# A change to a kernel

A Trainium2 kernel in Tile for eight cores. Each change is traced through the code before it is run; then its result is given, and at the end why.

## The inputs

From the reference program:

~~~python
D_MODEL = 2048
BATCH = 1
SEQ = 512
DEPTH = 1
CHUNK = 64
PLE_DIM = 256
D_MIX = D_MODEL
RET_WIDTH = D_MIX // 2
DIFF_WIDTH = D_MIX - RET_WIDTH
RET_HEADS = 8
RET_DV = RET_WIDTH // RET_HEADS
RET_DK = RET_DV // 2
DIFF_HEADS = 8
DIFF_DV = DIFF_WIDTH // DIFF_HEADS
DIFF_DH = DIFF_DV // 2
Q_BLOCK = 128
ROPE_BASE = 10000.0
EPS = 1e-6
RET_Q_COLS = RET_HEADS * RET_DK
RET_K_COLS = RET_HEADS * RET_DK
RET_V_COLS = RET_WIDTH
RET_G_COLS = RET_WIDTH
DIFF_Q_COLS = DIFF_HEADS * 2 * DIFF_DH
DIFF_K_COLS = DIFF_HEADS * 2 * DIFF_DH
DIFF_V_COLS = DIFF_WIDTH
DIFF_G_COLS = DIFF_WIDTH
D_IN = RET_Q_COLS + RET_K_COLS + RET_V_COLS + RET_G_COLS + DIFF_Q_COLS + DIFF_K_COLS + DIFF_V_COLS + DIFF_G_COLS
kernel_name = 'hybrid_retention_diffattn_layer'
F32 = jnp.float32
_first_inputs = setup_float32
_narrow_inputs = setup_float32
~~~

The reference program's inputs, by name, type and shape, before any split over the cores:

~~~text
x: bfloat16 [1, 512, 2048]
p: bfloat16 [1, 1, 512, 256]
attn_norm: bfloat16 [1, 2048]
w_in: bfloat16 [1, 2048, 7168]
ret_gn: bfloat16 [1, 1024]
diff_qn: bfloat16 [1, 64]
diff_kn: bfloat16 [1, 64]
diff_lq1: bfloat16 [1, 64]
diff_lk1: bfloat16 [1, 64]
diff_lq2: bfloat16 [1, 64]
diff_lk2: bfloat16 [1, 64]
diff_subln: bfloat16 [1, 128]
w_out: bfloat16 [1, 2048, 2048]
ple_norm: bfloat16 [1, 2048]
w_ple_gate: bfloat16 [1, 2048, 2048]
w_ple_proj: bfloat16 [1, 256, 2048]
~~~

## The kernel

This version passes the check below.

~~~python
import math
import numpy as np
import ml_dtypes
import concourse.bass as bass
from concourse import mybir
F32 = mybir.dt.float32
BF = mybir.dt.bfloat16
AF = mybir.ActivationFunctionType
OP = mybir.AluOpType
AX = mybir.AxisListType
P = 128
S = 512
D = 2048
NT = S // P
NK = D // P
EPS = 1e-6
LAM_INIT = 0.8 - 0.6 * math.exp(-0.3 * 0)
NEG = -1.0e30
GROUPS = [list(range(8))]
def input_shard_spec():
    return {}
def _rope_pack():
    selq = np.zeros((128, 128), np.float32)
    rotq = np.zeros((128, 128), np.float32)
    selk = np.zeros((128, 128), np.float32)
    rotk = np.zeros((128, 128), np.float32)
    for a in range(64):
        selq[a, a] = 1.0
        selk[64 + a, a] = 1.0
    for a in range(32):
        rotq[a + 32, a] = -1.0
        rotq[a, a + 32] = 1.0
        rotk[64 + a + 32, a] = -1.0
        rotk[64 + a, a + 32] = 1.0
    inv_freq = 10000.0 ** (-np.arange(32, dtype=np.float64) / 32)
    ang = np.arange(S, dtype=np.float64)[None, :] * inv_freq[:, None]
    cos = np.tile(np.cos(ang), (4, 1)).astype(np.float32)
    sin = np.tile(np.sin(ang), (4, 1)).astype(np.float32)
    pack = np.concatenate([selq, rotq, selk, rotk, cos, sin], axis=1)
    return pack.astype(ml_dtypes.bfloat16)
def _decay_pack():
    out = np.zeros((8, 128, 512), np.float64)
    j = np.arange(128)[:, None]
    i = np.arange(512)[None, :]
    dist = np.abs(i - j)
    keep = (j // 64) <= (i // 64)
    for h in range(8):
        lg = np.log1p(-np.exp2(-5.0 - h))
        out[h] = np.where(keep, np.exp(dist * lg), 0.0) * (64.0 ** -0.5)
    return out.astype(np.float32).astype(ml_dtypes.bfloat16)
I32 = mybir.dt.int32
KAPPA = 2.0 ** -40
SS_MAX = 2.0 ** 48
LAM_MAX = 2.0 ** 52
EXP_MAX = 88.0
def _rsqrt(nc, pool, x, n, tag):
    sh = pool.tile([P, n], I32, name=tag + "s")
    nc.vector.tensor_scalar(sh[:], x.bitcast(I32), 1, None, OP.logical_shift_right)
    y = pool.tile([P, n], F32, name=tag + "y")
    nc.vector.tensor_scalar(y[:].bitcast(I32), sh[:], -1.0, 1597463007.0, OP.mult, OP.add)
    t = pool.tile([P, n], F32, name=tag + "t")
    for _ in range(2):
        nc.vector.tensor_tensor(t[:], x, y[:], OP.mult)
        nc.vector.scalar_tensor_tensor(t[:], t[:], -0.5, y[:], OP.mult, OP.mult)
        nc.vector.scalar_tensor_tensor(y[:], t[:], 1.5, y[:], OP.add, OP.mult)
    return y
class _Fill:
    def __init__(self):
        self.queue = []
        self.done = 0
    def add(self, gen):
        self.queue.append(gen)
    def to(self, cycles):
        while self.done < cycles and self.queue:
            try:
                self.done += next(self.queue[0])
            except StopIteration:
                self.queue.pop(0)
def kernel(tc, ins, outs):
    nc = tc.nc
    out = outs[0][0]
    x = ins["x"][0]
    w_in = ins["w_in"][0]
    w_out = ins["w_out"][0]
    w_g = ins["w_ple_gate"][0]
    w_p = ins["w_ple_proj"][0]
    p_in = ins["p"][0, 0]
    rope_d = nc.inline_tensor(_rope_pack(), name="krope")
    ident_d = nc.inline_tensor(np.eye(128, dtype=np.float32).astype(ml_dtypes.bfloat16), name="kident")
    decay_d = nc.inline_tensor(_decay_pack(), name="kdecay")
    def after(inst, earlier):
        tc.add_manual_dep(inst.ins, earlier.ins.name,
                          mybir.DependencyInfo(mybir.DependencyClass.NoSync, mybir.DependencyReason.DATA),
                          reason="issue order")
        return inst
    from contextlib import ExitStack
    with ExitStack() as es:
        cp = es.enter_context(tc.sbuf_pool(name="const", bufs=1))
        wk = es.enter_context(tc.sbuf_pool(name="work", bufs=2))
        acc = es.enter_context(tc.psum_pool(name="acc", bufs=4))
        scp = es.enter_context(tc.psum_pool(name="scp", bufs=4))
        mall = [cp.tile([P, 8, 2, P], BF, name=f"mall{t}") for t in range(NT)]
        hall = [cp.tile([P, 8, 129], I32, name=f"hall{t}") for t in range(NT)]
        oall = [cp.tile([P, 8, 256], BF, name=f"oall{t}") for t in range(NT)]
        cc = es.enter_context(tc.collective(
            replica_groups=GROUPS, shared_outs=[t_[:] for t_ in (*mall, *hall, *oall)], sems=12))
        ident = cp.tile([P, P], BF, name="ident")
        nc.scalar.dma_start(out=ident[:], in_=ident_d[:, :])
        vecs = cp.tile([22, P], BF, name="vecs")
        nc.scalar.dma_start(out=vecs[0:16, :], in_=ins["attn_norm"][0].rearrange("(k p) -> k p", p=P))
        groups = [(0, 2), (2, 2), (4, 4), (8, 4), (12, 4)]
        xs_t, w1_t = [], []
        for gi, (k0, nk) in enumerate(groups):
            xs_t.append(cp.tile([P, NT, nk * P], BF, name=f"xin{gi}"))
            w1_t.append(cp.tile([P, nk, 3, P], BF, name=f"w1_{gi}"))
        def load_x(gi):
            k0, nk = groups[gi]
            nc.sync.dma_start(
                out=xs_t[gi][:], in_=x[:, k0 * P:(k0 + nk) * P].rearrange("(t p) c -> p t c", p=P))
        load_x(0)
        pid = nc.sync.partition_id()
        gpid = nc.gpsimd.partition_id()
        w_seg = w_in.rearrange("(k p) (s c) -> p k s c", p=P, s=7)
        def load_w1(gi):
            k0, nk = groups[gi]
            for j in range(3):
                nc.sync.dma_start(out=w1_t[gi][:, :, j, :], in_=w_seg[:, k0:k0 + nk, 3 + j, bass.ds(pid * P, P)])
        load_w1(0)
        for gi in range(1, len(groups)):
            load_x(gi)
            load_w1(gi)
        wv = [cp.tile([P, 8, P], BF, name=f"wv{i}") for i in range(2)]
        for i in range(2):
            nc.sync.dma_start(out=wv[i][:], in_=w_seg[:, 8 * i:8 * i + 8, 1, bass.ds(pid * P, P)])
        rope = cp.tile([P, 512 + 1024], BF, name="rope")
        wqk = [cp.tile([P, 8, 2, 64], BF, name=f"wqk{i}") for i in range(2)]
        w_qk = w_in[:, 0:1024].rearrange("(k p) (s c) -> p k s c", p=P, s=2)
        for i in range(2):
            for j in range(2):
                nc.sync.dma_start(out=wqk[i][:, :, j, :], in_=w_qk[:, 8 * i:8 * i + 8, j, bass.ds(pid * 64, 64)])
        nc.sync.dma_start(out=rope[:], in_=rope_d[:, :])
        wgt = [cp.tile([P, 8, 2, P], BF, name=f"wgt{i}") for i in range(2)]
        for i in range(2):
            for j, seg in enumerate((2, 6)):
                nc.sync.dma_start(out=wgt[i][:, :, j, :], in_=w_seg[:, 8 * i:8 * i + 8, seg, bass.ds(pid * P, P)])
        wo = cp.tile([P, 2, 8, 256], BF, name="wo")
        nc.sync.dma_start(
            out=wo[:].rearrange("p a r c -> p (a r) c"),
            in_=w_out.rearrange("(q p) c -> p q c", p=P)[:, :, bass.ds(pid * 256, 256)])
        xcol = cp.tile([P, NT, 256], BF, name="xcol")
        nc.sync.dma_start(
            out=xcol[:], in_=x.rearrange("(t p) c -> p t c", p=P)[:, :, bass.ds(pid * 256, 256)])
        wpj = cp.tile([P, 2, 256], BF, name="wpj")
        nc.sync.dma_start(
            out=wpj[:], in_=w_p.rearrange("(q p) c -> p q c", p=P)[:, :, bass.ds(pid * 256, 256)])
        pin = cp.tile([P, NT, 256], BF, name="pin")
        nc.sync.dma_start(out=pin[:], in_=p_in.rearrange("(t p) c -> p t c", p=P))
        wg = cp.tile([P, NK, 256], BF, name="wg")
        nc.sync.dma_start(
            out=wg[:], in_=w_g.rearrange("(q p) c -> p q c", p=P)[:, :, bass.ds(pid * 256, 256)])
        junkw = cp.tile([P, S], BF, name="junkw")
        nc.vector.memset(junkw[:], 0.0)
        ones2 = cp.tile([P, 2], BF, name="ones2")
        nc.gpsimd.memset(ones2[:], 0.0)
        nc.gpsimd.memset(ones2[0:64, 0:1], 1.0)
        nc.gpsimd.memset(ones2[64:128, 1:2], 1.0)
        mlhs = cp.tile([P, P], BF, name="mlhs")
        nc.gpsimd.memset(mlhs[:], 0.0)
        nc.gpsimd.memset(mlhs[0:1, 0:64], 1.0)
        mrhs = cp.tile([P, 64], BF, name="mrhs")
        nc.gpsimd.memset(mrhs[:], 0.0)
        nc.gpsimd.memset(mrhs[0:1, :], NEG)
        qz = [cp.tile([P, S], BF, name=f"qz{c}") for c in range(2)]
        nc.gpsimd.memset(qz[0][64:128, :], 0.0)
        nc.gpsimd.memset(qz[1][0:64, :], 0.0)
        nc.gpsimd.dma_start(out=vecs[16:17, :], in_=ins["ret_gn"][:, bass.ds(gpid * P, P)])
        nc.gpsimd.dma_start(out=vecs[17:18, :], in_=ins["diff_subln"][:, :])
        nc.gpsimd.dma_start(
            out=vecs[18:20, :], in_=ins["ple_norm"][0, bass.ds(gpid * 256, 256)].rearrange("(k p) -> k p", p=P))
        for c in range(2):
            nc.gpsimd.dma_start(out=vecs[20:21, c * 64:(c + 1) * 64], in_=ins["diff_qn"][:, :])
            nc.gpsimd.dma_start(out=vecs[21:22, c * 64:(c + 1) * 64], in_=ins["diff_kn"][:, :])
        lq = cp.tile([P, 4, 64], BF, name="lq")
        for n, key in enumerate(["diff_lq1", "diff_lq2", "diff_lk1", "diff_lk2"]):
            nc.gpsimd.dma_start(out=lq[:, n, :], in_=ins[key][0:1, :].broadcast_to([P, 64]))
        selq = rope[:, 0:128]
        rotq = rope[:, 128:256]
        selk = rope[:, 256:384]
        rotk = rope[:, 384:512]
        cosT = rope[:, 512:1024]
        sinT = rope[:, 1024:1536]
        decay = cp.tile([P, 512], BF, name="decay")
        nc.gpsimd.dma_start(out=decay[:], in_=decay_d[bass.ds(gpid, 1), :, :].rearrange("a p c -> p (a c)"))
        warm = acc.tile([P, S], F32, name="acc")
        for _ in range(6):
            nc.tensor.matmul(warm[:], junkw[:, 0:P], junkw[:], start=True, stop=True)
        gcol = cp.tile([P, 22], F32, name="gcol")
        gps = scp.tile([P, 16], BF, name="sc")
        nc.tensor.transpose(gps[:], vecs[0:16, :], ident[0:16, 0:16])
        nc.vector.tensor_copy(gcol[:, 0:16], gps[:])
        ssp = cp.tile([P, NT, len(groups)], F32, name="ssp")
        xT = [cp.tile([P, S], BF, name=f"xT{k}") for k in range(NK)]
        a_q = acc.tile([P, S], F32, name="acc")
        a_kv = [acc.tile([P, 2, 2, P], F32, name="acc") for _ in range(2)]
        where = {k0 + kk: (gi, kk) for gi, (k0, nk) in enumerate(groups) for kk in range(nk)}
        def transpose_x(k):
            gi, kk = where[k]
            ps = scp.tile([P, S], BF, name="sc")
            for t in range(NT):
                nc.tensor.transpose(ps[:, t * P:(t + 1) * P], xs_t[gi][:, t, kk * P:(kk + 1) * P], ident[:])
            if k % 4 == 3:
                nc.scalar.activation(xT[k][:], ps[:], AF.Copy, scale=gcol[:, k:k + 1])
            else:
                nc.vector.tensor_scalar(xT[k][:], ps[:], gcol[:, k:k + 1], None, OP.mult)
            if kk == groups[gi][1] - 1:
                for t in range(NT):
                    junk = wk.tile([P, 512], BF, name="junk")
                    nc.scalar.activation(junk[:, 0:groups[gi][1] * P], xs_t[gi][:, t, :], AF.Square,
                                         accum_out=ssp[:, t, gi:gi + 1])
        def project1(k):
            gi, kk = where[k]
            w = w1_t[gi]
            nc.tensor.matmul(a_q[:], w[:, kk, 0, :], xT[k][:], start=(k == 0), stop=(k == NK - 1))
            for t in range(NT):
                nc.tensor.matmul(a_kv[t // 2][:, t % 2, :, :].rearrange("p a c -> p (a c)"),
                                 xT[k][:, t * P:(t + 1) * P],
                                 w[:, kk, 1:3, :].rearrange("p a c -> p (a c)"),
                                 start=(k == 0 and t % 2 == 0), stop=(k == NK - 1 and t % 2 == 1))
        transpose_x(0)
        transpose_x(1)
        for k in range(NK):
            if k + 2 < NK:
                transpose_x(k + 2)
            project1(k)
        gps2 = scp.tile([P, 22], BF, name="sc")
        nc.tensor.transpose(gps2[:], vecs[0:22, :], ident[0:22, 0:22])
        nc.vector.tensor_copy(gcol[:, 16:20], gps2[:, 16:20])
        nc.vector.tensor_scalar(gcol[:, 20:21], gps2[:, 20:21], 64.0 ** -0.5, None, OP.mult)
        nc.vector.tensor_copy(gcol[:, 21:22], gps2[:, 21:22])
        vtok = cp.tile([P, NT], F32, name="vtok")
        nc.vector.reduce_sum(vtok[:], ssp[:], AX.X)
        nc.vector.tensor_scalar(vtok[:], vtok[:], 1.0 / D, EPS, OP.mult, OP.add)
        rs = cp.tile([P, NT], F32, name="rs")
        nc.scalar.activation(rs[:], vtok[:], AF.Sqrt)
        nc.vector.reciprocal(rs[:], rs[:])
        rs2 = cp.tile([P, NT], F32, name="rs2")
        nc.vector.tensor_tensor(rs2[:], rs[:], rs[:], OP.mult)
        rsh = cp.tile([P, NT], F32, name="rsh")
        nc.vector.tensor_scalar(rsh[:], rs[:], 0.5, None, OP.mult)
        epsv = cp.tile([P, NT], F32, name="epsv")
        nc.vector.tensor_scalar(epsv[:], vtok[:], EPS, None, OP.mult)
        epsv64 = cp.tile([P, NT, 2], F32, name="epsv64")
        for c in range(2):
            nc.vector.tensor_scalar(epsv64[:, :, c], vtok[:], 64 * EPS, None, OP.mult)
        fill = _Fill()
        a_rv = acc.tile([P, NT, P], F32, name="acc")
        rv = cp.tile([P, NT, P], BF, name="rv")
        def proj_rv():
            for k in range(NK):
                for t in range(NT):
                    nc.tensor.matmul(a_rv[:, t, :], xT[k][:, t * P:(t + 1) * P], wv[k // 8][:, k % 8, :],
                                     start=(k == 0 and t == 0), stop=(k == NK - 1 and t == NT - 1))
                yield 512
            for t in range(NT):
                nc.scalar.activation(rv[:, t, :], a_rv[:, t, :], AF.Copy, scale=rs2[:, t:t + 1])
            yield 0
        rA = cp.tile([P, S], BF, name="rA")
        rB = cp.tile([P, S], BF, name="rB")
        def proj_rqk():
            a_r = acc.tile([P, S], F32, name="acc")
            for k in range(NK):
                nc.tensor.matmul(a_r[:], wqk[k // 8][:, k % 8, :, :].rearrange("p a c -> p (a c)"), xT[k][:],
                                 start=(k == 0), stop=(k == NK - 1))
                yield 512
            nc.vector.tensor_tensor(rA[:], a_r[:], cosT, OP.mult)
            nc.vector.tensor_tensor(rB[:], a_r[:], sinT, OP.mult)
            yield 0
        u = [cp.tile([P, 2, P], BF, name=f"u{t}") for t in range(NT)]
        def proj_g(t):
            ag = acc.tile([P, 2, P], F32, name="acc")
            for k in range(NK):
                nc.tensor.matmul(ag[:].rearrange("p a c -> p (a c)"), xT[k][:, t * P:(t + 1) * P],
                                 wgt[k // 8][:, k % 8, :, :].rearrange("p a c -> p (a c)"),
                                 start=(k == 0), stop=(k == NK - 1))
                yield 256
            th = wk.tile([P, 2, P], BF, name="th")
            nc.scalar.activation(th[:], ag[:], AF.Tanh, scale=rsh[:, t:t + 1])
            nc.vector.scalar_tensor_tensor(u[t][:], th[:], 1.0, ag[:], OP.add, OP.mult)
            yield 0
        fill.add(proj_rv())
        fill.add(proj_rqk())
        for t in range(NT):
            fill.add(proj_g(t))
        dv = cp.tile([P, NT, P], BF, name="dv")
        kn = cp.tile([P, S], BF, name="kn")
        ksq = cp.tile([P, NT, 2, 64], F32, name="ksq")
        kss = cp.tile([P, NT, 2], F32, name="kss")
        kr = cp.tile([P, NT, 2], F32, name="kr")
        kt = cp.tile([P, NT, 2, 64], BF, name="kt")
        for hf in range(2):
            nc.scalar.activation(ksq[:, 2 * hf:2 * hf + 2, :, :].rearrange("p t a c -> p t (a c)"),
                                 a_kv[hf][:, :, 0, :], AF.Square)
        nc.vector.reduce_sum(kss[:], ksq[:], AX.X)
        nc.vector.tensor_tensor(kss[:], kss[:], epsv64[:], OP.add)
        nc.scalar.activation(kr[:], kss[:], AF.Sqrt, scale=1.0 / 64)
        nc.vector.reciprocal(kr[:], kr[:])
        for hf in range(2):
            sl = slice(2 * hf, 2 * hf + 2)
            last_kt = nc.vector.tensor_tensor(
                kt[:, sl, :, :], a_kv[hf][:, :, 0, :].rearrange("p t (a c) -> p t a c", a=2),
                kr[:, sl, :].unsqueeze(3).broadcast_to([P, 2, 2, 64]), OP.mult)
        qsq = cp.tile([P, S], BF, name="qsq")
        nc.scalar.activation(qsq[:], a_q[:], AF.Square)
        for c in range(2):
            r = slice(64 * c, 64 * c + 64)
            if c == 0:
                nc.vector.tensor_scalar(qz[c][r, :], a_q[r, :], gcol[r, 20:21], None, OP.mult)
            else:
                nc.scalar.activation(qz[c][r, :], a_q[r, :], AF.Copy, scale=gcol[r, 20:21])
        for t in range(NT):
            nc.scalar.activation(dv[:, t, :], a_kv[t // 2][:, t % 2, 1, :], AF.Copy, scale=rs[:, t:t + 1])
        fill.to(4000)
        qps = scp.tile([P, NT, 2], F32, name="sc")
        for t in range(NT):
            nc.tensor.matmul(qps[:, t, :], qsq[:, t * P:(t + 1) * P], ones2[:], start=True, stop=True)
        qss = cp.tile([P, NT, 2], F32, name="qss")
        nc.vector.tensor_tensor(qss[:], qps[:], epsv64[:], OP.add)
        qr = cp.tile([P, NT, 2], F32, name="qr")
        last_sqrt = nc.scalar.activation(qr[:], qss[:], AF.Sqrt, scale=1.0 / 64)
        nc.vector.reciprocal(qr[:], qr[:])
        lm = cp.tile([P, 2, 64], F32, name="lm")
        after(nc.vector.tensor_tensor(lm[:], lq[:, 0:2, :], lq[:, 2:4, :], OP.mult), last_kt)
        ls = cp.tile([P, 2], F32, name="ls")
        nc.vector.reduce_sum(ls[:], lm[:], AX.X)
        nc.vector.tensor_scalar(ls[:], ls[:], EXP_MAX, None, OP.min)
        le = cp.tile([P, 2], F32, name="le")
        after(nc.scalar.activation(le[:], ls[:], AF.Exp), last_sqrt)
        lamc = cp.tile([P, 2], F32, name="lamc")
        nc.gpsimd.memset(lamc[:, 0:1], KAPPA)
        nc.vector.scalar_tensor_tensor(lamc[:, 1:2], le[:, 1:2], -LAM_INIT, le[:, 0:1], OP.add, OP.subtract)
        nc.vector.tensor_scalar(lamc[:, 1:2], lamc[:, 1:2], KAPPA, LAM_MAX, OP.mult, OP.min)
        nc.vector.tensor_scalar(lamc[:, 1:2], lamc[:, 1:2], -LAM_MAX, None, OP.max)
        fill.to(5000)
        kps = scp.tile([P, S], BF, name="sc")
        for t in range(NT):
            nc.tensor.transpose(kps[:, t * P:(t + 1) * P], kt[:, t, :, :].rearrange("p a c -> p (a c)"), ident[:])
        nc.scalar.activation(kn[:], kps[:], AF.Copy, scale=gcol[:, 21:22])
        raw = [cp.tile([P, 2, P], BF, name=f"raw{t}") for t in range(NT)]
        ssm = [cp.tile([P, 2], F32, name=f"ssm{t}") for t in range(NT)]
        state = {}
        def scores(t):
            nk = (t + 1) * P
            scs = []
            mx = wk.tile([P, 2], F32, name="mx")
            l2 = wk.tile([P, 2], F32, name="l2")
            for c in range(2):
                sc = scp.tile([P, S], F32, name="sc")
                nc.tensor.matmul(sc[:, 0:nk], qz[c][:, t * P:(t + 1) * P], kn[:, 0:nk], start=True, stop=False)
                nc.tensor.matmul(sc[:, nk - 64:nk], mlhs[:], mrhs[:], start=False, stop=True)
                nc.vector.reduce_max(mx[:, c:c + 1], sc[:, 0:nk], AX.X)
                scs.append(sc)
            ngm = wk.tile([P, 2], F32, name="ngm")
            nc.vector.scalar_tensor_tensor(ngm[:], mx[:], -1.0, qr[:, t, :], OP.mult, OP.mult)
            e2 = []
            for c in range(2):
                e = wk.tile([P, S], BF, name=f"e{c}")
                nc.scalar.activation(e[:, 0:nk], scs[c][:, 0:nk], AF.Exp, bias=ngm[:, c:c + 1],
                                     scale=qr[:, t, c:c + 1], accum_out=l2[:, c:c + 1])
                e2.append(e)
            r2 = wk.tile([P, 2], F32, name="r2")
            nc.vector.reciprocal(r2[:], l2[:])
            nc.vector.tensor_tensor(r2[:], r2[:], lamc[:], OP.mult)
            a1 = wk.tile([P, S], BF, name="a1")
            nc.vector.tensor_scalar(a1[:, 0:nk], e2[1][:, 0:nk], r2[:, 1:2], None, OP.mult)
            a0 = wk.tile([P, S], BF, name="a0")
            nc.vector.scalar_tensor_tensor(a0[:, 0:nk], e2[0][:, 0:nk], r2[:, 0:1], a1[:, 0:nk], OP.mult, OP.add)
            state[t] = a0
        def attn_T(t):
            nk = (t + 1) * P
            at = scp.tile([P, S], BF, name="sc")
            for kb in range(t + 1):
                nc.tensor.transpose(at[:, kb * P:(kb + 1) * P], state[t][:, kb * P:(kb + 1) * P], ident[:])
            ats = wk.tile([P, S], BF, name="ats")
            if t % 2:
                nc.scalar.copy(ats[:, 0:nk], at[:, 0:nk])
            else:
                nc.vector.tensor_copy(ats[:, 0:nk], at[:, 0:nk])
            state[t] = ats
        def attn_pv(t):
            do = scp.tile([P, P], F32, name="sc")
            for kb in range(t + 1):
                nc.tensor.matmul(do[:], state[t][:, kb * P:(kb + 1) * P], dv[:, kb, :], start=(kb == 0), stop=(kb == t))
            j2 = wk.tile([P, P], F32, name="j2")
            nc.scalar.activation(j2[:], do[:], AF.Square, accum_out=ssm[t][:, 1:2])
            nc.vector.tensor_copy(raw[t][:, 1, :], do[:])
        qk_r = [cp.tile([P, S], BF, name=nm) for nm in ("rq", "rk")]
        def rotate(i):
            sel, rot = ((selq, rotq), (selk, rotk))[i]
            ps = scp.tile([P, S], F32, name="sc")
            nc.tensor.matmul(ps[:], sel, rA[:], start=True, stop=False)
            nc.tensor.matmul(ps[:], rot, rB[:], start=False, stop=True)
            nc.scalar.copy(qk_r[i][:], ps[:])
        pts = [cp.tile([P, S - b * P], BF, name=f"pt{b}") for b in range(NT)]
        def ret_scores(b):
            n = S - b * P
            ps = scp.tile([P, S], F32, name="sc")
            nc.tensor.matmul(ps[:, 0:n], qk_r[1][:, b * P:(b + 1) * P], qk_r[0][:, b * P:S], start=True, stop=True)
            nc.vector.tensor_tensor(pts[b][:], ps[:, 0:n], decay[:, 0:n], OP.mult)
        def ret_pv(t):
            ro = scp.tile([P, P], F32, name="sc")
            for b in range(t + 1):
                nc.tensor.matmul(ro[:], pts[b][:, (t - b) * P:(t - b + 1) * P], rv[:, b, :],
                                 start=(b == 0), stop=(b == t))
            j2 = wk.tile([P, P], F32, name="j2")
            nc.scalar.activation(j2[:], ro[:], AF.Square, accum_out=ssm[t][:, 0:1])
            nc.vector.tensor_copy(raw[t][:, 0, :], ro[:])
        mm = [cp.tile([P, 2, P], BF, name=f"mm{t}") for t in range(NT)]
        def norms(t):
            vs = wk.tile([P, 2], F32, name="vs")
            nc.vector.scalar_tensor_tensor(vs[:, 0:1], ssm[t][:, 0:1], 1.0 / P, epsv[:, t:t + 1], OP.mult, OP.add)
            nc.vector.tensor_scalar(vs[:, 1:2], ssm[t][:, 1:2], 1.0 / P, EPS * KAPPA * KAPPA, OP.mult, OP.add)
            fin = wk.tile([P, 2], F32, name="fin")
            nc.vector.memset(fin[:, 0:1], 1.0)
            nc.vector.tensor_scalar(fin[:, 1:2], ssm[t][:, 1:2], SS_MAX, 1.0 - LAM_INIT, OP.is_lt, OP.mult)
            nc.vector.tensor_scalar(fin[:], fin[:], rsh[:, t:t + 1], None, OP.mult)
            fn = _rsqrt(nc, wk, vs[:], 2, "fn")
            nc.vector.tensor_tensor(fn[:], fn[:], fin[:], OP.mult)
            for a in range(2):
                nc.vector.scalar_tensor_tensor(mm[t][:, a, :], raw[t][:, a, :], fn[:, a:a + 1],
                                               u[t][:, a, :], OP.mult, OP.mult)
        def send_m(t):
            mp = scp.tile([P, 2, P], BF, name="sc")
            for a in range(2):
                nc.tensor.transpose(mp[:, a, :], mm[t][:, a, :], ident[:])
            ms = cp.tile([P, 2, P], BF, name=f"ms{t}")
            nc.vector.tensor_scalar(ms[:, 0, :], mp[:, 0, :], gcol[:, 16:17], None, OP.mult)
            nc.scalar.activation(ms[:, 1, :], mp[:, 1, :], AF.Copy, scale=gcol[:, 17:18])
            cc.remote_dma_broadcast_einops(
                mall[t][:].rearrange("p r a c -> p r (a c)"), ms[:].rearrange("p a c -> p (a c)"),
                remote_sem=cc.sems[t], repeat="R p f -> S p R f")
            cc.wait_inc(cc.sems[t], 16, acquire=[mall[t][:]])
        pT = cp.tile([P, 2, S], BF, name="pT")
        pp = cp.tile([P, NT, 256], F32, name="pp")
        def p_T():
            for a in range(2):
                ps = scp.tile([P, S], BF, name="sc")
                for t in range(NT):
                    nc.tensor.transpose(ps[:, t * P:(t + 1) * P], pin[:, t, a * P:(a + 1) * P], ident[:])
                nc.scalar.copy(pT[:, a, :], ps[:])
        def p_proj(t):
            ps = scp.tile([P, 256], F32, name="sc")
            for a in range(2):
                nc.tensor.matmul(ps[:], pT[:, a, t * P:(t + 1) * P], wpj[:, a, :], start=(a == 0), stop=(a == 1))
            nc.scalar.activation(pp[:, t, :], ps[:], AF.Copy, scale=0.5)
        hb = cp.tile([P, NT, 256], BF, name="hb")
        hs = [cp.tile([P, 129], I32, name=f"hs{t}") for t in range(NT)]
        def proj_out(t):
            hp = acc.tile([P, 256], F32, name="acc")
            for a in range(2):
                for r in range(8):
                    nc.tensor.matmul(hp[:], mall[t][:, r, a, :], wo[:, a, r, :],
                                     start=(a == 0 and r == 0), stop=(a == 1 and r == 7))
            nc.vector.tensor_tensor(hb[:, t, :], hp[:], xcol[:, t, :], OP.add)
            j3 = wk.tile([P, 256], F32, name="j3")
            nc.scalar.activation(j3[:], hb[:, t, :], AF.Square, accum_out=hs[t][:, 128:129].bitcast(F32))
        def send_h(t):
            hx = scp.tile([P, 2, P], BF, name="sc")
            for ct in range(2):
                nc.tensor.transpose(hx[:, ct, :], hb[:, t, ct * P:(ct + 1) * P], ident[:])
            nc.vector.tensor_scalar(hs[t][:, 0:64].bitcast(BF), hx[:, 0, :], gcol[:, 18:19], None, OP.mult)
            nc.scalar.activation(hs[t][:, 64:128].bitcast(BF), hx[:, 1, :], AF.Copy, scale=gcol[:, 19:20])
            cc.remote_dma_broadcast_einops(hall[t][:], hs[t][:], remote_sem=cc.sems[4 + t], repeat="R p f -> S p R f")
            cc.wait_inc(cc.sems[4 + t], 16, acquire=[hall[t][:]])
        def gate(t):
            gp = acc.tile([P, 256], F32, name="acc")
            for r in range(8):
                for ct in range(2):
                    nc.tensor.matmul(gp[:], hall[t][:, r, ct * 64:(ct + 1) * 64].bitcast(BF), wg[:, r * 2 + ct, :],
                                     start=(r == 0 and ct == 0), stop=(r == 7 and ct == 1))
            hss = wk.tile([P, 1], F32, name="hss")
            nc.vector.reduce_sum(hss[:], hall[t][:, :, 128:129].bitcast(F32).rearrange("p r a -> p (r a)"), AX.X)
            nc.vector.tensor_scalar(hss[:], hss[:], 1.0 / D, EPS, OP.mult, OP.add)
            rh = _rsqrt(nc, wk, hss[:], 1, "rh")
            nc.vector.tensor_scalar(rh[:], rh[:], 0.5, None, OP.mult)
            th = wk.tile([P, 256], BF, name="tg")
            nc.scalar.activation(th[:], gp[:], AF.Tanh, scale=rh[:])
            o1 = wk.tile([P, 256], F32, name="o1")
            nc.vector.scalar_tensor_tensor(o1[:], th[:], 1.0, pp[:, t, :], OP.add, OP.mult)
            ob = cp.tile([P, 256], BF, name=f"ob{t}")
            nc.vector.tensor_tensor(ob[:], o1[:], hb[:, t, :], OP.add)
            cc.remote_dma_broadcast_einops(oall[t][:], ob[:], remote_sem=cc.sems[8 + t], repeat="R p f -> S p R f")
            cc.wait_inc(cc.sems[8 + t], 16, acquire=[oall[t][:]])
            nc.sync.dma_start(out=out[t * P:(t + 1) * P, :], in_=oall[t][:].rearrange("p r c -> p (r c)"))
        steps = [
            (6500, scores, 0), (7500, scores, 1), (10000, attn_T, 0), (11000, attn_pv, 0), (11000, scores, 2),
            (13000, attn_T, 1), (14000, attn_pv, 1), (14500, scores, 3), (16000, attn_T, 2), (17200, rotate, 0),
            (17200, attn_pv, 2), (17700, rotate, 1), (19000, attn_T, 3), (19500, ret_scores, 0), (19800, ret_scores, 1),
            (20500, attn_pv, 3), (20500, ret_scores, 2), (20800, ret_scores, 3), (21500, ret_pv, 0), (21800, ret_pv, 1),
            (22300, ret_pv, 2), (22600, ret_pv, 3), (22600, norms, 0), (24400, send_m, 0), (24600, norms, 1), (26000, send_m, 1),
            (28700, norms, 2), (29800, send_m, 2), (30000, proj_out, 0), (32000, send_h, 0),
        ]
        for at, fn_, t in steps:
            fill.to(at)
            fn_(t)
        fill.to(1 << 30)
        norms(3)
        p_T()
        send_m(3)
        for t in range(NT):
            p_proj(t)
        proj_out(1)
        proj_out(2)
        send_h(1)
        proj_out(3)
        send_h(2)
        gate(0)
        send_h(3)
        for t in range(1, NT):
            gate(t)
~~~

## The check

Each version is built for the chip and then run in the instruction-level simulator with its race detector on. The run must end, and the outputs must be finite and agree with the reference within bounds. A version can fail by a data race, a semaphore race, a deadlock, NaN or inf, wrong values, a read of memory that it has not written, or a refusal by the build. The simulator fills memory that was never written with NaN and refuses most reads of bytes that still belong to an earlier tile. Tile gives a tile its slot at its first write; tiles of one tag take their slots in the order in which the code first writes them, while other ready work may be reordered; a deadlock over slots is found when the kernel is built.

## Change 1, to the kernel above

~~~diff
--- before.py
+++ after.py
@@ -96,7 +96,7 @@
     from contextlib import ExitStack
     with ExitStack() as es:
         cp = es.enter_context(tc.sbuf_pool(name="const", bufs=1))
-        wk = es.enter_context(tc.sbuf_pool(name="work", bufs=2))
+        wk = es.enter_context(tc.sbuf_pool(name="work", bufs=3))
         acc = es.enter_context(tc.psum_pool(name="acc", bufs=4))
         scp = es.enter_context(tc.psum_pool(name="scp", bufs=4))
         mall = [cp.tile([P, 8, 2, P], BF, name=f"mall{t}") for t in range(NT)]
@@ -118,20 +118,23 @@
             nc.sync.dma_start(
                 out=xs_t[gi][:], in_=x[:, k0 * P:(k0 + nk) * P].rearrange("(t p) c -> p t c", p=P))
         load_x(0)
+        load_x(1)
         pid = nc.sync.partition_id()
         gpid = nc.gpsimd.partition_id()
         w_seg = w_in.rearrange("(k p) (s c) -> p k s c", p=P, s=7)
         def load_w1(gi):
             k0, nk = groups[gi]
+            if nk == 2:
+                for kk in range(nk):
+                    nc.sync.dma_start(out=w1_t[gi][:, kk, :, :], in_=w_seg[:, k0 + kk, 3:6, bass.ds(pid * P, P)])
+                return
             for j in range(3):
                 nc.sync.dma_start(out=w1_t[gi][:, :, j, :], in_=w_seg[:, k0:k0 + nk, 3 + j, bass.ds(pid * P, P)])
         load_w1(0)
-        for gi in range(1, len(groups)):
+        load_w1(1)
+        for gi in range(2, len(groups)):
             load_x(gi)
             load_w1(gi)
-        wv = [cp.tile([P, 8, P], BF, name=f"wv{i}") for i in range(2)]
-        for i in range(2):
-            nc.sync.dma_start(out=wv[i][:], in_=w_seg[:, 8 * i:8 * i + 8, 1, bass.ds(pid * P, P)])
         rope = cp.tile([P, 512 + 1024], BF, name="rope")
         wqk = [cp.tile([P, 8, 2, 64], BF, name=f"wqk{i}") for i in range(2)]
         w_qk = w_in[:, 0:1024].rearrange("(k p) (s c) -> p k s c", p=P, s=2)
@@ -139,6 +142,9 @@
             for j in range(2):
                 nc.sync.dma_start(out=wqk[i][:, :, j, :], in_=w_qk[:, 8 * i:8 * i + 8, j, bass.ds(pid * 64, 64)])
         nc.sync.dma_start(out=rope[:], in_=rope_d[:, :])
+        wv = [cp.tile([P, 8, P], BF, name=f"wv{i}") for i in range(2)]
+        for i in range(2):
+            nc.sync.dma_start(out=wv[i][:], in_=w_seg[:, 8 * i:8 * i + 8, 1, bass.ds(pid * P, P)])
         wgt = [cp.tile([P, 8, 2, P], BF, name=f"wgt{i}") for i in range(2)]
         for i in range(2):
             for j, seg in enumerate((2, 6)):
@@ -272,8 +278,10 @@
                 nc.tensor.matmul(a_r[:], wqk[k // 8][:, k % 8, :, :].rearrange("p a c -> p (a c)"), xT[k][:],
                                  start=(k == 0), stop=(k == NK - 1))
                 yield 512
-            nc.vector.tensor_tensor(rA[:], a_r[:], cosT, OP.mult)
-            nc.vector.tensor_tensor(rB[:], a_r[:], sinT, OP.mult)
+            z = cp.tile([P, S], BF, name="z")
+            nc.scalar.copy(z[:], a_r[:])
+            nc.vector.tensor_tensor(rA[:], z[:], cosT, OP.mult)
+            nc.gpsimd.tensor_tensor(rB[:], z[:], sinT, OP.mult)
             yield 0
         u = [cp.tile([P, 2, P], BF, name=f"u{t}") for t in range(NT)]
         def proj_g(t):
@@ -287,8 +295,8 @@
             nc.scalar.activation(th[:], ag[:], AF.Tanh, scale=rsh[:, t:t + 1])
             nc.vector.scalar_tensor_tensor(u[t][:], th[:], 1.0, ag[:], OP.add, OP.mult)
             yield 0
+        fill.add(proj_rqk())
         fill.add(proj_rv())
-        fill.add(proj_rqk())
         for t in range(NT):
             fill.add(proj_g(t))
         dv = cp.tile([P, NT, P], BF, name="dv")
@@ -317,9 +325,7 @@
                 nc.vector.tensor_scalar(qz[c][r, :], a_q[r, :], gcol[r, 20:21], None, OP.mult)
             else:
                 nc.scalar.activation(qz[c][r, :], a_q[r, :], AF.Copy, scale=gcol[r, 20:21])
-        for t in range(NT):
-            nc.scalar.activation(dv[:, t, :], a_kv[t // 2][:, t % 2, 1, :], AF.Copy, scale=rs[:, t:t + 1])
-        fill.to(4000)
+        fill.to(1000)
         qps = scp.tile([P, NT, 2], F32, name="sc")
         for t in range(NT):
             nc.tensor.matmul(qps[:, t, :], qsq[:, t * P:(t + 1) * P], ones2[:], start=True, stop=True)
@@ -328,25 +334,29 @@
         qr = cp.tile([P, NT, 2], F32, name="qr")
         last_sqrt = nc.scalar.activation(qr[:], qss[:], AF.Sqrt, scale=1.0 / 64)
         nc.vector.reciprocal(qr[:], qr[:])
+        tab = cp.tile([P, 1], F32, name="tab")
+        table = after(nc.scalar.activation(tab[:], ones2[:, 0:1], AF.Exp), last_sqrt)
         lm = cp.tile([P, 2, 64], F32, name="lm")
         after(nc.vector.tensor_tensor(lm[:], lq[:, 0:2, :], lq[:, 2:4, :], OP.mult), last_kt)
         ls = cp.tile([P, 2], F32, name="ls")
         nc.vector.reduce_sum(ls[:], lm[:], AX.X)
         nc.vector.tensor_scalar(ls[:], ls[:], EXP_MAX, None, OP.min)
         le = cp.tile([P, 2], F32, name="le")
-        after(nc.scalar.activation(le[:], ls[:], AF.Exp), last_sqrt)
+        after(nc.scalar.activation(le[:], ls[:], AF.Exp), table)
         lamc = cp.tile([P, 2], F32, name="lamc")
         nc.gpsimd.memset(lamc[:, 0:1], KAPPA)
         nc.vector.scalar_tensor_tensor(lamc[:, 1:2], le[:, 1:2], -LAM_INIT, le[:, 0:1], OP.add, OP.subtract)
         nc.vector.tensor_scalar(lamc[:, 1:2], lamc[:, 1:2], KAPPA, LAM_MAX, OP.mult, OP.min)
         nc.vector.tensor_scalar(lamc[:, 1:2], lamc[:, 1:2], -LAM_MAX, None, OP.max)
-        fill.to(5000)
+        fill.to(1500)
         kps = scp.tile([P, S], BF, name="sc")
         for t in range(NT):
             nc.tensor.transpose(kps[:, t * P:(t + 1) * P], kt[:, t, :, :].rearrange("p a c -> p (a c)"), ident[:])
-        nc.scalar.activation(kn[:], kps[:], AF.Copy, scale=gcol[:, 21:22])
+        kn_i = after(nc.scalar.activation(kn[:], kps[:], AF.Copy, scale=gcol[:, 21:22]), table)
+        for t in range(NT):
+            after(nc.scalar.activation(dv[:, t, :], a_kv[t // 2][:, t % 2, 1, :], AF.Copy, scale=rs[:, t:t + 1]), kn_i)
         raw = [cp.tile([P, 2, P], BF, name=f"raw{t}") for t in range(NT)]
-        ssm = [cp.tile([P, 2], F32, name=f"ssm{t}") for t in range(NT)]
+        ssm = cp.tile([P, 2, NT], F32, name="ssm")
         state = {}
         def scores(t):
             nk = (t + 1) * P
@@ -371,7 +381,7 @@
             nc.vector.reciprocal(r2[:], l2[:])
             nc.vector.tensor_tensor(r2[:], r2[:], lamc[:], OP.mult)
             a1 = wk.tile([P, S], BF, name="a1")
-            nc.vector.tensor_scalar(a1[:, 0:nk], e2[1][:, 0:nk], r2[:, 1:2], None, OP.mult)
+            nc.gpsimd.tensor_scalar(a1[:, 0:nk], e2[1][:, 0:nk], r2[:, 1:2], None, OP.mult)
             a0 = wk.tile([P, S], BF, name="a0")
             nc.vector.scalar_tensor_tensor(a0[:, 0:nk], e2[0][:, 0:nk], r2[:, 0:1], a1[:, 0:nk], OP.mult, OP.add)
             state[t] = a0
@@ -391,8 +401,8 @@
             for kb in range(t + 1):
                 nc.tensor.matmul(do[:], state[t][:, kb * P:(kb + 1) * P], dv[:, kb, :], start=(kb == 0), stop=(kb == t))
             j2 = wk.tile([P, P], F32, name="j2")
-            nc.scalar.activation(j2[:], do[:], AF.Square, accum_out=ssm[t][:, 1:2])
-            nc.vector.tensor_copy(raw[t][:, 1, :], do[:])
+            nc.scalar.copy(raw[t][:, 1, :], do[:])
+            nc.scalar.activation(j2[:], raw[t][:, 1, :], AF.Square, accum_out=ssm[:, 1, t:t + 1])
         qk_r = [cp.tile([P, S], BF, name=nm) for nm in ("rq", "rk")]
         def rotate(i):
             sel, rot = ((selq, rotq), (selk, rotk))[i]
@@ -412,23 +422,28 @@
                 nc.tensor.matmul(ro[:], pts[b][:, (t - b) * P:(t - b + 1) * P], rv[:, b, :],
                                  start=(b == 0), stop=(b == t))
             j2 = wk.tile([P, P], F32, name="j2")
-            nc.scalar.activation(j2[:], ro[:], AF.Square, accum_out=ssm[t][:, 0:1])
-            nc.vector.tensor_copy(raw[t][:, 0, :], ro[:])
+            nc.scalar.copy(raw[t][:, 0, :], ro[:])
+            nc.scalar.activation(j2[:], raw[t][:, 0, :], AF.Square, accum_out=ssm[:, 0, t:t + 1])
         mm = [cp.tile([P, 2, P], BF, name=f"mm{t}") for t in range(NT)]
-        def norms(t):
-            vs = wk.tile([P, 2], F32, name="vs")
-            nc.vector.scalar_tensor_tensor(vs[:, 0:1], ssm[t][:, 0:1], 1.0 / P, epsv[:, t:t + 1], OP.mult, OP.add)
-            nc.vector.tensor_scalar(vs[:, 1:2], ssm[t][:, 1:2], 1.0 / P, EPS * KAPPA * KAPPA, OP.mult, OP.add)
-            fin = wk.tile([P, 2], F32, name="fin")
-            nc.vector.memset(fin[:, 0:1], 1.0)
-            nc.vector.tensor_scalar(fin[:, 1:2], ssm[t][:, 1:2], SS_MAX, 1.0 - LAM_INIT, OP.is_lt, OP.mult)
-            nc.vector.tensor_scalar(fin[:], fin[:], rsh[:, t:t + 1], None, OP.mult)
-            fn = _rsqrt(nc, wk, vs[:], 2, "fn")
-            nc.vector.tensor_tensor(fn[:], fn[:], fin[:], OP.mult)
+        vs = cp.tile([P, 2, NT], F32, name="vs")
+        fin = cp.tile([P, 2, NT], F32, name="fin")
+        state["fn"] = None
+        def norms(_):
+            nc.vector.scalar_tensor_tensor(vs[:, 0, :], ssm[:, 0, :], 1.0 / P, epsv[:], OP.mult, OP.add)
+            nc.vector.tensor_scalar(vs[:, 1, :], ssm[:, 1, :], 1.0 / P, EPS * KAPPA * KAPPA, OP.mult, OP.add)
+            fn = _rsqrt(nc, cp, vs[:].rearrange("p a t -> p (a t)"), 2 * NT, "fn")
+            nc.gpsimd.tensor_copy(fin[:, 0, :], rsh[:])
+            nc.gpsimd.tensor_scalar(fin[:, 1, :], ssm[:, 1, :], SS_MAX, 1.0 - LAM_INIT, OP.is_lt, OP.mult)
+            nc.gpsimd.tensor_tensor(fin[:, 1, :], fin[:, 1, :], rsh[:], OP.mult)
+            nc.vector.tensor_tensor(fn[:], fn[:], fin[:].rearrange("p a t -> p (a t)"), OP.mult)
+            state["fn"] = fn
+        def mult(t):
             for a in range(2):
-                nc.vector.scalar_tensor_tensor(mm[t][:, a, :], raw[t][:, a, :], fn[:, a:a + 1],
-                                               u[t][:, a, :], OP.mult, OP.mult)
+                (nc.vector, nc.vector)[a].scalar_tensor_tensor(
+                    mm[t][:, a, :], raw[t][:, a, :], state["fn"][:, a * NT + t:a * NT + t + 1],
+                    u[t][:, a, :], OP.mult, OP.mult)
         def send_m(t):
+            mult(t)
             mp = scp.tile([P, 2, P], BF, name="sc")
             for a in range(2):
                 nc.tensor.transpose(mp[:, a, :], mm[t][:, a, :], ident[:])
@@ -492,28 +507,18 @@
             cc.wait_inc(cc.sems[8 + t], 16, acquire=[oall[t][:]])
             nc.sync.dma_start(out=out[t * P:(t + 1) * P, :], in_=oall[t][:].rearrange("p r c -> p (r c)"))
         steps = [
-            (6500, scores, 0), (7500, scores, 1), (10000, attn_T, 0), (11000, attn_pv, 0), (11000, scores, 2),
-            (13000, attn_T, 1), (14000, attn_pv, 1), (14500, scores, 3), (16000, attn_T, 2), (17200, rotate, 0),
-            (17200, attn_pv, 2), (17700, rotate, 1), (19000, attn_T, 3), (19500, ret_scores, 0), (19800, ret_scores, 1),
-            (20500, attn_pv, 3), (20500, ret_scores, 2), (20800, ret_scores, 3), (21500, ret_pv, 0), (21800, ret_pv, 1),
-            (22300, ret_pv, 2), (22600, ret_pv, 3), (22600, norms, 0), (24400, send_m, 0), (24600, norms, 1), (26000, send_m, 1),
-            (28700, norms, 2), (29800, send_m, 2), (30000, proj_out, 0), (32000, send_h, 0),
+            (1500, scores, 0), (2000, scores, 1), (2500, attn_T, 0), (2500, attn_pv, 0), (3000, scores, 2),
+            (3500, attn_T, 1), (3500, attn_pv, 1), (4500, scores, 3), (5500, attn_T, 2), (5500, attn_pv, 2),
+            (8200, rotate, 0), (8200, rotate, 1), (8200, attn_T, 3), (8200, attn_pv, 3), (8700, ret_scores, 0),
+            (8700, ret_scores, 1), (9200, ret_scores, 2), (9200, ret_scores, 3),
+            (16400, ret_pv, 0), (16400, ret_pv, 1), (16400, ret_pv, 2), (16400, ret_pv, 3), (16400, norms, 0),
+            (20500, send_m, 0), (24600, send_m, 1), (28700, send_m, 2), (28700, proj_out, 0),
+            (28700, send_h, 0), (1 << 30, send_m, 3), (0, proj_out, 1), (0, send_h, 1), (0, proj_out, 2), (0, send_h, 2),
+            (0, gate, 0), (0, proj_out, 3), (0, send_h, 3), (0, gate, 1), (0, gate, 2), (0, gate, 3),
         ]
+        fill_p = lambda: [p_T(), *[p_proj(t) for t in range(NT)]]
         for at, fn_, t in steps:
             fill.to(at)
+            if fn_ is gate and t == 0:
+                fill_p()
             fn_(t)
-        fill.to(1 << 30)
-        norms(3)
-        p_T()
-        send_m(3)
-        for t in range(NT):
-            p_proj(t)
-        proj_out(1)
-        proj_out(2)
-        send_h(1)
-        proj_out(3)
-        send_h(2)
-        gate(0)
-        send_h(3)
-        for t in range(1, NT):
-            gate(t)
~~~

### Trace

1. Hunks, in order.
 - `wk` goes from `bufs=2` to `bufs=3`, so every work tag grows by one slot.
 - `load_x(1)` moves up. Groups 0 and 1 load `w1_t` per `kk` with three segments in one DMA.
 - The `wv` loads move after `rope`.
 - `proj_rqk` copies `a_r` to a new SBUF tile `z`, and `rB` is then made on GpSimd.
 - `proj_rqk` is queued before `proj_rv`.
 - The `dv` copies move after `kn`. The fill targets become 1000 and 1500. `tab`/`table` is a new Exp.
 - `ssm` becomes one tile `[P, 2, NT]`, and `raw` is written by ScalarE before the Square.
 - `a1` moves to GpSimd.
 - `norms` runs once for all t, `mult(t)` is new, and `vs`, `fin` and the `fn` tiles live in `cp`.
 - The step list is renumbered and absorbs the tail. `fill_p` runs before `gate(0)`.

2. Weight loads. For group 0, `w_seg[:, 0, 3:6, ds]` has shape [128, 3, 128] and `w1_t[0][:, 0, :, :]` has the same. kk = 0 and 1 fill both entries. Group 1 uses k0 + kk = 2 and 3. Segment 3 + j lands at j, as before. `pid` is set before `load_w1(0)`. The loop from 2 covers groups 2 to 4 with the old form, so no `xs_t` or `w1_t` byte is lost. `wv` is still created before `proj_rv` is traced.

3. SBUF space, in bytes per partition.
 - `mall` 16384, `hall` 16512, `oall` 16384, `xin` 16384, `w1` 12288, `xT` 16384: 94336.
 - `wv` 4096, `rope` 3072, `wqk` 4096, `wgt` 8192, `wo` 8192, `xcol` 2048, `wpj` 1024, `pin` 2048, `wg` 8192: 40960, running 135296.
 - `ident`, `vecs`, `junkw`, masks, `qz`, `lq`, `decay`, `gcol`, `ssp` come to about 5700. `rv`, `rA`, `rB`, `z`, `u`, `dv`, `kn`, `ksq`, `kt`, `qsq`, `lm` come to about 12800. Running about 153800.
 - `raw`, `qk_r`, `pts`, `mm`, `ms`, `pT`, `pp`, `hb`, `hs`, `ob`: about 23200. With small tiles, about 177600.
 - `wk` per slot: `junk` 1024, `th` 512, `e0`, `e1`, `a1`, `a0`, `ats` 5120, `j2` 512, `j3` 1024, `tg` 512, `o1` 1024, eight small tiles padded to 32: 9984. Three slots take 29952.
 The total is near 207600. The Trainium skill gives about 208 KiB usable, 212992. It fits with about 5 KiB spare. Whether the collective context takes any hidden space is not printed.

4. Does the fill schedule write `rA` and `rB` before `rotate`? `proj_rqk` yields 16 × 512 = 8192. Targets 1000, 1500, 2000 up to 5500 stop at 1024, 1536, 2048 up to 5632. At `(8200, rotate, 0)` the count reaches 8192, which is below 8200, so `next` runs the `z`, `rA`, `rB` block and yields 0. The generator ends and `proj_rv` adds 512, giving 8704. The writes precede `rotate(0)` in the trace.

5. `rv` before `ret_pv`: `proj_rv` ends at 16384, below 16400, so its four activations are traced. Then `proj_g(0)` adds 256. `u[0]` completes at 20480 < 20500, `u[1]` at 24576 < 24600, `u[2]` at 28672 < 28700, and `u[3]` under `1 << 30`. Each `send_m(t)` with its `mult(t)` follows its `u[t]`.

6. PSUM slots of tag `acc`, by first write: `warm`, `a_q`, `a_kv[0]`, `a_kv[1]`, `a_r`, `a_rv`, `ag0`, `ag1`, `ag2`, `ag3`, then `hp0` and on. `a_rv` is declared before `a_r`, but its first matmul comes after 8192 cycles of fill, so `a_r` is fifth and takes the slot of `warm`. `a_rv` can take the slot of `a_q`, read last by `qsq` and `qz`, both traced earlier. `ag0` and `ag1` can take the `a_kv` slots, now held until the moved `dv` copies. Could those copies wait on something behind `ag0`? They follow `kn_i`, which needs `kps`, `kt` and `table`; `table` follows `last_sqrt`, which needs `qps`. All of these come before `proj_g(0)` in code order, so no cycle arises. The later tiles `hp0`, `hp1` can take the slots of older gate tiles, whose reads end in their own generators.

7. Tag `sc` has four slots. `qps` and `kps` are drained by `qss` and `kn`. `scores(0)` and `scores(1)` take two each and release after Exp; `at` comes after. None of these reads waits for a later `sc` tile.

8. Manual edges that are new or changed: `table` after `last_sqrt`, `le` after `table`, `kn_i` after `table`, `dv` after `kn_i`. All are ScalarE instructions in trace order, so NoSync ordering on that queue is acyclic. `tab` reads `ones2`, fully written by GpSimd memsets.

9. GpSimd operands. The skill says GpSimd cannot reach PSUM. `rB` reads `z` and `sinT`, both SBUF; `a1` reads `e2[1]` and `r2`; `fin` reads `rsh` and `ssm`. All are SBUF and start at partition 0. The consumers on VectorE and TensorE are ordered by Tile's tracked dependencies. In `fin[:, 1, :]` the second Pool op works in place on partitions each core owns, so no other core's bytes are involved.

10. `norms`. `ssm[:, 1, t]` is written by `attn_pv(0..3)` and `ssm[:, 0, t]` by `ret_pv(0..3)`. `attn_pv(3)` sits at 8200 and `ret_pv(3)` directly before `norms`, so all eight columns are written. `vs` rearranged gives column a·NT + t, n = 2·NT = 8. `state["fn"]` is indexed `a * NT + t`, which matches. `fin` has `rsh` for a = 0 and (1 − LAM_INIT)·`rsh` or 0 for a = 1, as before. `epsv[:]` is [P, 4] against `ssm[:, 0, :]`.

11. Numbers. `z` adds one bf16 rounding before a product that was already rounded to bf16. The Square now reads bf16 `raw`; bf16 keeps the fp32 exponent, so the KAPPA-scaled values do not underflow. Both effects are about 2^-9 relative.

12. Work tiles. `a0` of t = 2 and 3 are live together, with three slots available. `ats` is read at once by `attn_pv`. `j2` is written only as scratch.

13. Tail. `send_m` and `send_h` use `cc.sems[t]` and `cc.sems[4 + t]` once each, and `gate` uses `cc.sems[8 + t]`. `send_m(3)` precedes `proj_out(3)`, and `send_h(t)` precedes `gate(t)`. `fill_p` writes `pT` and all of `pp` before `gate(0)`. Each landing buffer is written by one broadcast only. The body of `cc.wait_inc` is not printed.

14. Weighing. No certain fault was found. The riskiest new access is the GpSimd read feeding `rB`; `nc.scalar.copy(z[:], a_r[:])` closes its PSUM question, and the 8192 < 8200 count closes its order. Left over are the SBUF margin, and the acceptance of `is_lt` on GpSimd, on which the Trainium skill does not say. A pass is forecast, with a build refusal as the main alternative.

Verdict before the run: it passes the check (chance of passing: 82 in 100).

### Result

The version passed the check.

## Why change 1 passed

A near version read memory that it had not written, or went out of bounds:

~~~text
concourse.bass_interp.WorkerFailure: Worker process crashed during simulation: 1 (exit code 1), 2 (exit code 1), 3 (exit code 1), 4 (exit code 1), 5 (exit code 1), 6 (exit code 1), 7 (exit code 1), 8 (exit code 1)
Worker 1 raised RuntimeError: Attempt to read data for sbuf tensor rA_484 (id: 95) accessed memory that's uninitialized
(The other workers' errors are in this exception's `raised`, and on stderr.)
~~~

From that version to this one:

~~~diff
--- before.py
+++ after.py
@@ -510,5 +510,5 @@
             (1500, scores, 0), (2000, scores, 1), (2500, attn_T, 0), (2500, attn_pv, 0), (3000, scores, 2),
             (3500, attn_T, 1), (3500, attn_pv, 1), (4500, scores, 3), (5500, attn_T, 2), (5500, attn_pv, 2),
-            (8192, rotate, 0), (8192, rotate, 1), (8192, attn_T, 3), (8192, attn_pv, 3), (8700, ret_scores, 0),
+            (8200, rotate, 0), (8200, rotate, 1), (8200, attn_T, 3), (8200, attn_pv, 3), (8700, ret_scores, 0),
             (8700, ret_scores, 1), (9200, ret_scores, 2), (9200, ret_scores, 3),
             (16400, ret_pv, 0), (16400, ret_pv, 1), (16400, ret_pv, 2), (16400, ret_pv, 3), (16400, norms, 0),
~~~

The easiest place to break was `rotate`, whose matmuls read `rA` and `rB`. They are written only in the block of `proj_rqk` that follows its matmul loop, now reached through `fill.to(8200)`. The code decides this: `to` calls `next` only `while self.done < cycles`, and the block after the loop runs only on one further `next`.

`proj_rqk` is now first in the queue and yields 16 × 512 = 8192. With `(8200, rotate, 0)`, 8192 < 8200, so another `next` traces `z`, `rA` and `rB` and yields 0. The generator then ends and `proj_rv` brings the count to 8704. Only then is `rotate` traced, so Tile sees write before read.

The near version had `(8192, rotate, 0)`. There 8192 < 8192 is false, the block stays untraced, and the matmul on `rA` is emitted ahead of any write. Its message names that tile: "Attempt to read data for sbuf tensor rA_484 (id: 95) accessed memory that's uninitialized".

In the kernel before the change `proj_rqk` came second and reached 16384, below the 17200 of `rotate`.

The same strict test holds at 16384 < 16400 for `rv`, and at 20480, 24576 and 28672 for `u[0]` to `u[2]` ahead of each `send_m`. Shrinking those was not run.

The trace in hindsight. The forecast was right. Step 4 decided it: it counted 8192 against 8200 and saw that one more `next` traces the block. Step 5 applied the same test to `rv` and `u`. 

The result settles for the build and simulator the two doubts left in step 14, the space margin and `is_lt` on GpSimd. `cc.wait_inc`, whose body step 13 left open, declares 16 counts, two from each of eight senders, and holds this core's later accesses of the acquired buffer until they have come. A chip run was not run. Step 13 rested on that left-out body. Step 14 put the GpSimd operand of `rB` first as the risk, while the near version shows that the tighter one was the count in step 4.

To carry over. When generators are reordered or step targets renumbered in such a filler, check that each target strictly exceeds the running count at the producer's last counted yield, the generators queued before it included, because the writes after its last counted yield need one more `next`.
